# A change to a kernel

A Trainium2 kernel in raw Bass. Each change is traced through the code before it is run; then its result is given, and at the end why.

## The inputs

From the reference program:

~~~python
D_MODEL = 1024
BATCH = 1
SEQ = 1024
DEPTH = 1
MIX_WIDTH = D_MODEL
SB_HEADS = 8
SB_HEAD_DIM = 64
SB_WIDTH = SB_HEADS * SB_HEAD_DIM
SB_SCALE = SB_HEAD_DIM ** -0.5
MLA_HEADS = 4
QK_NOPE = 128
QK_ROPE = 64
V_DIM = 128
Q_LORA = 256
KV_LORA = 128
MLA_WIDTH = MLA_HEADS * V_DIM
MLA_SCALE = (QK_NOPE + QK_ROPE) ** -0.5
ROPE_BASE = 10000.0
IN_COLS = 3 * SB_WIDTH + Q_LORA + KV_LORA + QK_ROPE
D_FF = 4 * D_MODEL
BLOCK_Q = 128
NORM_EPS = 1e-6
_first_inputs = first_inputs
_narrow_inputs = first_inputs
DEPTH_2 = 2
BLOCK = 128
HEAD_DIM = 64
N_HEADS_FOX = 16
N_HEADS_DIL = 16
WIDTH_FOX = N_HEADS_FOX * HEAD_DIM
WIDTH_DIL = N_HEADS_DIL * HEAD_DIM
DIL_PATTERNS = ((128, 1), (512, 4), (2048, 16))
N_HEADS_RET = 4
RET_QK_DIM = 256
RET_V_DIM = 512
RET_CHUNK = 128
ROT_BASE = 10000.0
EPS = 1e-6
NEG = -1e30
N_EVEN = (DEPTH_2 + 1) // 2
N_ODD = DEPTH_2 // 2
EVEN_IN = 4 * WIDTH_FOX + N_HEADS_FOX + 4 * WIDTH_DIL
EVEN_MIX = WIDTH_FOX + WIDTH_DIL
f32 = jnp.float32
def setup_inputs(seed=0):
    out = dict(first_inputs(seed))
    for name, value in second_inputs(seed + 1).items():
        if name != "x":
            out[name + "_2"] = value
    return out
def setup_inputs(seed=0):
    import zlib
    import numpy as np
    out = dict(_drawn_inputs(seed))
    spreads = {}
    factors = {'even_norm_2': 8.0, 'even_b_f_2': 3.947, 'odd_norm_2': 64.0, 'final_norm_2': 7.38}
    for name, (base, spread) in spreads.items():
        noise = np.random.default_rng([zlib.crc32(name.encode()), seed]).standard_normal(out[name].shape)
        drawn = base * np.exp(spread * noise) if base else spread * noise
        out[name] = __import__('jax').numpy.asarray(drawn.astype(out[name].dtype))
    for name, factor in factors.items():
        out[name] = (out[name] * factor).astype(out[name].dtype)
    return out
~~~

## The kernel

This version passes the check below. Parts that the changes do not touch are left out, as marked.

~~~python
from contextlib import ExitStack
import numpy as np
import concourse.bass as bass
from concourse import mybir
ALU = mybir.AluOpType
ACT = mybir.ActivationFunctionType
F32 = mybir.dt.float32
FR = mybir.dt.float32r
BF16 = mybir.dt.bfloat16
I32 = mybir.dt.int32
P = 128
SEQ = 1024
D = 1024
KT = D // P
TT = SEQ // P
HALF = 512
# ... lines 17 to 20 left out
MLA_HEADS, NOPE, ROPE, V_DIM = 4, 128, 64, 128
Q_LORA, KV_LORA = 256, 128
MLA_SCALE = (NOPE + ROPE) ** -0.5
LATENT_COLS = 2 * MLA_HEADS * (NOPE + ROPE) + MLA_HEADS * (NOPE + V_DIM)
# ... lines 25 to 28 left out
PAIRS = HEADS // 2
DIL_BASE = 4 * WIDTH + HEADS
RET_HEADS, RET_QK, RET_V = 4, 256, 512
# ... lines 32 to 39 left out
        self.sem = sem
        self.base = 0
    def at(self, v):
        return v + self.base
    def close(self, counts):
        self.base += counts
def shape_tables():
# ... lines 47 to 58 left out
    decay = np.where(late >= 0, gamma[:, None, None] ** np.maximum(late, 0)[None], 0.0) * RET_QK ** -0.5
# ... lines 60 to 65 left out
def program(nc, x, positions, attn_norm_g, w_in, q_a_norm_g, w_q_b, kv_a_norm_g, w_kv_b, sb_out_norm_g,
# ... lines 67 to 72 left out
        def sb(name, shape, dt=F32):
            return ctx.enter_context(nc.sbuf_tensor(f"{stage}_{name}", shape, dt))
        return sb
    sb0 = allocator(top, "all")
    ps = top.enter_context(nc.psum_tensor("ps", [P, 8, HALF], F32))
# ... lines 78 to 80 left out
    stored = sem("stored")
# ... lines 82 to 84 left out
    ln_done = sem("ln_done")
    root = sem("root")
    newton = sem("newton")
    normed = sem("normed")
# ... lines 89 to 97 left out
    dense_out = sem("dense_out")
    added = sem("added")
    doubled = sem("doubled")
    split_hi = sem("split_hi")
    split_lo = sem("split_lo")
# ... lines 103 to 107 left out
    v_out_dve = sem("v_out_dve")
    scores_ready = sem("scores_ready")
# ... lines 110 to 118 left out
    y_turned = sem("y_turned")
    y_out = sem("y_out")
# ... lines 121 to 123 left out
    decayed = sem("decayed")
    pv_done = sem("pv_done")
# ... lines 126 to 145 left out
    YT = nc.dram_tensor("scratch_yt", [2 * PAIRS, P, SEQ], F32).ap()
# ... lines 147 to 149 left out
    UH = sb0("u_hi", [P, KT, SEQ], FR)
    UL = sb0("u_lo", [P, KT, SEQ], FR)
# ... lines 152 to 217 left out
        sb = allocator(ctx, stage)
# ... lines 219 to 367 left out
        def __init__(self, sb, slots, base=None):
# ... lines 369 to 384 left out
    def w_split(pool, w, it, per, u, loads=1, fresh=False):
# ... lines 386 to 427 left out
    def product(dst, lhs, rhs, first, last, opens=False):
        (lh, ll), (rh, rl) = lhs, rhs
        ins = nc.tensor.matmul(dst, lh, rh, start=first, stop=False)
        if opens:
            ins.then_inc(w_used.sem, 1)
        nc.tensor.matmul(dst, lh, rl, start=False, stop=False)
        return nc.tensor.matmul(dst, ll, rh, start=False, stop=last)
# ... lines 435 to 477 left out
    def stick_stage(stage, rounds, weight, bases, w):
        ctx = ExitStack()
        sb = allocator(ctx, stage)
# ... lines 481 to 485 left out
        V = sb("v", [P, 2, TT, P])
# ... lines 487 to 511 left out
        def index(long, c):
            if long:
                return 2 * c - 1 if c else 0
            return 2 * c + 2 if c + 1 < NCY else 2 * NCY - 1
# ... lines 516 to 540 left out
        with block:
# ... lines 542 to 590 left out
            def _(pe):
# ... lines 592 to 610 left out
                def scores(long, c):
# ... lines 612 to 621 left out
                    S, at, n = scores_of(long, c), slice(qt * P, qt * P + P), width(long, c)
                    for c0 in range(0, n, HALF):
                        c1 = max(min(c0 + HALF, n), c0 + 2 * P)
# ... lines 625 to 778 left out
            def _(dve):
# ... lines 780 to 789 left out
                def later(long, c):
                    n, z, r, i = width(long, c), soft_of(long, c), later_of(long, c), index(long, c)
                    S = scores_of(long, c)[:, 0:n]
# ... lines 793 to 846 left out
    def even_stage(stage, kinds, rounds, weight, bases, b_f, w, after):
        ctx = ExitStack()
        sb = allocator(ctx, stage)
# ... lines 850 to 855 left out
        GT, GE = sb("gT", [P, SEQ]), sb("ge", [P, SEQ])
# ... lines 857 to 869 left out
        yT = sb("yT", [P, SEQ])
# ... lines 871 to 879 left out
        S = [ps[:, 0:2, :].rearrange("p b c -> p (b c)"), ps[:, 2:4, :].rearrange("p b c -> p (b c)")]
# ... lines 881 to 920 left out
        with block:
# ... lines 922 to 952 left out
            def _(pool):
# ... lines 954 to 991 left out
                nc.gpsimd.tensor_tensor(f_lo, f_raw.rearrange("p (b c) -> p b c", c=HALF), f_hi.bitcast(F32),
                                        ALU.subtract).then_inc(forget_w.sem, 1)
# ... lines 994 to 1001 left out
                for u in range(w.slots):
# ... lines 1003 to 1006 left out
                    nc.gpsimd.tensor_tensor(w.lo[:, u, :], w.raw[:, u, :], w.hi[:, u, :].bitcast(F32),
                                            ALU.subtract).then_inc(w_lo.sem, 1)
            @block.tensor
            def _(pe):
# ... lines 1011 to 1023 left out
                def turn_v(pair, g, bank):
                    if g == 0:
                        pe.wait_ge(dense_out.sem, dense_out.at(ND * pair + 6))
# ... lines 1027 to 1030 left out
                def scores(kind, pair, g, i, more):
                    s = HALF_TILES * g + i
                    hh, qt = s // TT, s % TT
                    if qt == 0:
                        pe.wait_ge(split_hi.sem, split_hi.at(6 * pair + 3 * hh + 3))
                        pe.wait_ge(split_lo.sem, split_lo.at(4 * pair + 2 * hh + 2))
                    if pair_starts(pair, s):
                        pe.wait_ge(scores_taken.sem, scores_taken.at(NS * pair + s - 1))
                    if qt in (4, 5) and hh == 0:
                        pe.wait_ge(dense_out.sem, dense_out.at(ND * pair + {4: 6, 5: 7}[qt]))
                        if qt == 4:
                            pe.wait_ge(v_out_dve.sem, v_out_dve.at(2 * pair + 2))
                    if qt in (4, 5) and hh == 1 and more:
                        pe.wait_ge(dense_out.sem, dense_out.at(ND * (pair + 1) + {4: 2, 5: 3}[qt]))
                    at = slice(qt * P, qt * P + P)
                    n = (qt + 1) * P
                    for c0 in range(0, n, HALF):
                        c1 = max(min(c0 + HALF, n), c0 + 2 * P)
# ... lines 1049 to 1054 left out
                    last.then_inc(scores_ready.sem, 1)
                def turn(pair, n, more):
# ... lines 1057 to 1059 left out
                    if n == 0:
                        pe.wait_ge(v_out_dve.sem, v_out_dve.at(2 * pair + 2))
# ... lines 1062 to 1082 left out
                def attend(kind, nxt, it, left):
                    for n in range(NP):
# ... lines 1085 to 1087 left out
                        if n in V_AT and nxt:
                            g = V_AT[n]
                            if g:
                                pe.wait_ge(v_out_dve.sem, v_out_dve.at(2 * (it + 1) + 1))
# ... lines 1092 to 1097 left out
                        for e in eighths_at(n) if nxt else ():
                            half = e // 4
                            if e % 4 == 0:
                                if HALF_BANK[half] == 7:
                                    before = {0: 0, 3: 1, 4: 4, 7: 5}[half]
                                    pe.wait_ge(dense_out.sem, dense_out.at(ND * (it + 1) + before))
# ... lines 1104 to 1121 left out
                for n in range(ND):
                    if n == 4:
                        forget()
                    if n >= 4:
                        pe.wait_ge(dense_out.sem, dense_out.at(n - 3))
# ... lines 1127 to 1130 left out
                pe.wait_ge(dense_out.sem, dense_out.at(ND))
# ... lines 1132 to 1137 left out
            def _(act):
                act.dma_start(dilated[:], tables["dilated"]).then_inc(gain_in.sem, 16)
                def take_half(pair, n, bank):
                    u, half = n // 2, n % 2
                    act.wait_ge(dense_done.sem, dense_done.at(ND * pair + n + 1))
                    nc.scalar.activation(NEXT[u][:, half * HALF:(half + 1) * HALF], ps[:, bank, :], ACT.Copy,
                                         scale=SB_DIM ** -0.5 if u == 0 else 1.0).then_inc(dense_out.sem, 1)
                def free(pair, n):
                    if n in (0, 2):
                        act.wait_ge(split_lo.sem, split_lo.at(4 * pair))
# ... lines 1148 to 1154 left out
                def split_of(pair, hh, i):
                    src, dst = ((QN, QHL), (KN, KHH), (KN, KHH))[i]
                    out_rows = main(1 - hh) if i == 2 else main(hh)
                    nc.scalar.activation(dst[out_rows, hh, :], src[main(hh), :], ACT.Copy).then_inc(split_hi.sem, 1)
                def v_hi(pair, g, bank):
# ... lines 1160 to 1165 left out
                    nc.scalar.activation(VS1[:, at, SB_DIM:P], rows[:, :, SB_DIM:P], ACT.Copy).then_inc(v_out_act.sem, 1)
                def gate(pair, i):
                    if i == 0:
                        act.wait_ge(dense_out.sem, dense_out.at(ND * pair + ND))
# ... lines 1170 to 1196 left out
                def part_out(pair, g):
# ... lines 1198 to 1200 left out
                    nc.scalar.activation(part[main(hh), :], O[main(1 - hh), :], ACT.Copy).then_inc(part_done.sem, 1)
                def store(it, G):
# ... lines 1203 to 1206 left out
                    act.wait_ge(y_out.sem, y_out.at(2 * of + G + 1))
                    act.dma_start(YT[bass.ds(of, 1), :, at].rearrange("a p t -> (a p) t"),
                                  yT[:, at]).then_inc(y_stored[G].sem, 16)
                def attend(kind, nxt, it, left):
                    for n in range(NP):
# ... lines 1212 to 1232 left out
                        if n in SPLIT_ACT and nxt:
                            hh, i = SPLIT_ACT[n]
                            if i == 0:
                                act.wait_ge(scores_ready.sem, scores_ready.at(NS * it + TT * (hh + 1)))
                            elif i == 1:
                                act.wait_ge(dense_out.sem, dense_out.at(ND * (it + 1) + 4))
# ... lines 1239 to 1257 left out
                for hh in range(2):
                    for i in range(3):
                        if hh == 0 and i == 0:
                            act.wait_ge(dense_out.sem, dense_out.at(4))
# ... lines 1262 to 1272 left out
                act.dma_start(NC, f_sum).then_inc(stored.sem, 16)
# ... lines 1274 to 1277 left out
                act.wait_ge(stored.sem, stored.at(16))
# ... lines 1279 to 1287 left out
            def _(dve):
                def gate(pair, i):
                    if i == 0:
                        dve.wait_ge(gate_exp.sem, gate_exp.at(4 * pair + 3))
                        nc.vector.scalar_tensor_tensor(out=GE[:], in0=GN[:], scalar=0.0, in1=GE[:], op0=ALU.min,
                                                       op1=ALU.subtract).then_inc(gate_step.sem, 1)
                    else:
                        dve.wait_ge(gate_exp.sem, gate_exp.at(4 * pair + 4))
                        nc.vector.tensor_tensor(GT[:], GN[:], GE[:], ALU.mult).then_inc(gate_step.sem, 1)
                def split_of(pair, hh, i):
                    m, o = main(hh), main(1 - hh)
                    if i == 0:
                        dve.wait_ge(split_hi.sem, split_hi.at(6 * pair + 3 * hh + 1))
                        ins = nc.vector.tensor_tensor(QHL[o, hh, :], QN[m, :], QHL[m, hh, :].bitcast(F32),
                                                      ALU.subtract)
                    else:
                        dve.wait_ge(split_hi.sem, split_hi.at(6 * pair + 3 * hh + 2))
                        ins = nc.vector.tensor_tensor(KLO[m, hh, :], KN[m, :], KHH[m, hh, :].bitcast(F32),
                                                      ALU.subtract)
                    ins.then_inc(split_lo.sem, 1)
                def v_lo(pair, g, bank):
# ... lines 1309 to 1313 left out
                    nc.vector.tensor_tensor(VS1[:, at, 0:SB_DIM], rows[:, :, SB_DIM:P],
                                            VS1[:, at, SB_DIM:P].bitcast(F32), ALU.subtract).then_inc(v_out_dve.sem, 1)
                def bounded(kind, pair, g, i):
# ... lines 1317 to 1326 left out
                    dve.wait_ge(scores_ready.sem, scores_ready.at(NS * pair + s + 1))
# ... lines 1328 to 1353 left out
                def gated(it, G):
# ... lines 1355 to 1360 left out
                    nc.vector.tensor_tensor(yT[:, at], yT[:, at], GT[:, at], ALU.mult).then_inc(y_out.sem, 1)
# ... lines 1362 to 1393 left out
                nc.vector.tensor_scalar(f_neg, f_z, fb[:, 0:1], -1.0, ALU.add, ALU.mult).then_inc(forget_dve.sem, 1)
# ... lines 1395 to 1440 left out
    def low_stage(stage, weight, C, KR, RC, RS, kept, load_after):
        ctx = ExitStack()
        sb = allocator(ctx, stage)
        w = Weights(sb, 5, kept)
        c0 = 3 * SB_WIDTH
# ... lines 1446 to 1465 left out
        with block:
# ... lines 1467 to 1481 left out
            def _(pe):
                w_open_pe(pe, w, opening=False)
                for u in range(5):
                    w_arrived(pe, w, 0, 5, u)
                    for half in range(2):
                        n = 2 * u + half
                        if n >= 6:
                            pe.wait_ge(dense_out.sem, dense_out.at(n - 5))
                        dense_unit(w, u, ps[:, n % 6, :], half).then_inc(dense_done.sem, 1)
                pe.wait_ge(dense_out.sem, dense_out.at(6))
# ... lines 1492 to 1499 left out
            def _(act):
# ... lines 1501 to 1504 left out
                for n in range(6):
                    u, half = n // 2, n % 2
                    act.wait_ge(dense_done.sem, dense_done.at(n + 1))
                    nc.scalar.activation(CT[:, u, half * HALF:half * HALF + HALF], ps[:, n % 6, :], ACT.Copy)\
                        .then_inc(dense_out.sem, 1)
                for t in range(TT):
                    act.wait_ge(turned.sem, turned.at(t + 1))
                    nc.scalar.activation(C[:, t, :], ps[:, 6 + t % 2, 0:3 * P], ACT.Copy).then_inc(hi_done.sem, 1)
# ... lines 1513 to 1572 left out
    def latent_weights(raw, WH, WL, XH, XL):
# ... lines 1574 to 1579 left out
        def split(pool):
            nc.gpsimd.tensor_copy(WH, raw).then_inc(step_pool.sem, 1)
            pool.wait_ge(step_pool.sem, step_pool.at(1))
            nc.gpsimd.tensor_tensor(WL, raw, WH.bitcast(F32), ALU.subtract).then_inc(step_pool.sem, 1)
# ... lines 1584 to 1595 left out
    def heads_stage(stage, CH, CL, WH, WL, XH, XL, KR, RC, RS, QR, TR, QN, KN, QRP, KRH, KRL, V):
# ... lines 1597 to 1606 left out
        for it in range(2):
# ... lines 1608 to 1617 left out
        def wait_taken(engine, n):
# ... lines 1619 to 1621 left out
            else:
                engine.wait_ge(dense_out.sem, dense_out.at(PLAIN.index(n) + 1))
# ... lines 1624 to 1626 left out
        with block:
# ... lines 1628 to 1650 left out
            def _(act):
                nc.scalar.activation(KRH, KR[:], ACT.Copy).then_inc(split_hi.sem, 1)
                def take(n):
# ... lines 1654 to 1658 left out
                    nc.scalar.activation(dst, ps[:, n % BANKS, :], ACT.Copy).then_inc(dense_out.sem, 1)
                for it in range(2):
                    own = [n for n in PLAIN if JOBS[n][0] != "v" and JOBS[n][1] // 2 == it]
                    for i, n in enumerate(own):
                        take(n)
                        if i in (3, 5):
                            hh = i // 4
                            act.wait_ge(rot_step.sem, rot_step.at(6 * it + 6))
                            nc.scalar.activation(QRP[main(hh), 2 * it + hh, :], QR[main(hh), :], ACT.Copy)\
                                .then_inc(split_hi.sem, 1)
# ... lines 1669 to 1672 left out
            def _(dve):
                dve.wait_ge(split_hi.sem, split_hi.at(1))
                nc.vector.tensor_tensor(KRL, KR[:], KRH.bitcast(F32), ALU.subtract).then_inc(split_lo.sem, 1)
                for it in range(2):
                    if it:
                        dve.wait_ge(split_hi.sem, split_hi.at(3))
                        dve.wait_ge(split_lo.sem, split_lo.at(3))
# ... lines 1680 to 1693 left out
                    for hh in range(2):
                        dve.wait_ge(split_hi.sem, split_hi.at(1 + 2 * it + hh + 1))
                        nc.vector.tensor_tensor(QRP[main(1 - hh), 2 * it + hh, :], QR[main(hh), :],
                                                QRP[main(hh), 2 * it + hh, :].bitcast(F32), ALU.subtract)\
                            .then_inc(split_lo.sem, 1)
# ... lines 1699 to 1703 left out
    def latent_stage(stage, QN, KN, QRP, KRH, KRL, V, rows, x, g_sb):
        ctx = ExitStack()
        sb = allocator(ctx, stage)
# ... lines 1707 to 1731 left out
        def index(long, c):
            if long:
                return 2 * c - 1 if c else 0
            return 2 * c + 2 if c + 1 < NCY else 2 * NCY - 1
# ... lines 1736 to 1757 left out
        with block:
# ... lines 1759 to 1766 left out
            def _(pe):
                def scores(long, c):
                    before = c - 1
                    if before >= 0:
                        pe.wait_ge(scores_taken.sem, scores_taken.at(index(long, before) + 1))
                    h, qt = c // CYCLES, tile_of(long, c)
                    S, at, n = scores_of(long), slice(qt * P, qt * P + P), width(long, c)
                    for c0 in range(0, n, HALF):
                        c1 = max(min(c0 + HALF, n), c0 + 2 * P)
                        nc.tensor.matmul(S[:, c0:c1], QN[:, h, at], KN[:, h, c0:c1], start=True, stop=False)
                    for c0 in range(0, n, HALF):
                        c1 = max(min(c0 + HALF, n), c0 + 2 * P)
                        nc.tensor.matmul(S[:, c0:c1], QRP[:, h, at], KRH[:, c0:c1], start=False, stop=False)
                        last = nc.tensor.matmul(S[:, c0:c1], QRP[:, h, at], KRL[:, c0:c1], start=False, stop=True)
                    last.then_inc(scores_ready.sem, 1)
                def turn(h):
                    long, c, js = blocks_of(h)
                    if js[0] == 0:
                        pe.wait_ge(probs_ready.sem, probs_ready.at(index(long, c) + 1))
                    if h >= 2:
                        evicted(pe, h - 2)
                    for i, j in enumerate(js):
# ... lines 1789 to 1791 left out
                def weigh(h):
# ... lines 1793 to 1798 left out
                    for i, j in enumerate(js):
                        last = nc.tensor.matmul(to, PT[:, h % RING, i * P:i * P + P],
                                                V[:, j, head * V_DIM:(head + 1) * V_DIM], start=j == 0, stop=j == qt)
                    last.then_inc(av_done.sem, 1)
                def turn_x(t):
                    pe.wait_ge(normed.sem, normed.at(t + 1))
# ... lines 1805 to 1825 left out
            def _(act):
                def probs(long, c):
                    s = column(long, c)
                    p = probs_of(long, c)
                    act.wait_ge(bound_ready.sem, bound_ready.at(index(long, c) + 1))
                    nc.scalar.activation(p, p, ACT.Exp, scale=MLA_SCALE, bias=nb[:, s], accum_out=tot[:, s])\
                        .then_inc(probs_ready.sem, 1)
                def probs_out(h):
# ... lines 1834 to 1838 left out
                    nc.scalar.activation(PT[:, h % RING, 0:n], T[h % 2][:, 0:n], ACT.Copy)\
# ... lines 1840 to 1846 left out
                def hi_of(t):
                    act.wait_ge(turned.sem, turned.at(t + 1))
                    nc.scalar.activation(UH[:, 0:W // P, t * P:t * P + P], TURN.rearrange("p (k c) -> p k c", c=P),
                                         ACT.Copy).then_inc(hi_done.sem, 1)
# ... lines 1851 to 1870 left out
            def _(dve):
                def bounded(long, c):
                    s, n, i, qt = column(long, c), width(long, c), index(long, c), tile_of(long, c)
                    if c >= 2:
                        dve.wait_ge(probs_turned.sem, probs_turned.at(3 * (c - 2) + (2 if long else 3)))
                    dve.wait_ge(scores_ready.sem, scores_ready.at(i + 1))
# ... lines 1877 to 1882 left out
                    nc.vector.tensor_scalar(nb[:, s], top_[:, s], -MLA_SCALE, None, ALU.mult)\
                        .then_inc(bound_ready.sem, 1)
                def inverse(long, c):
                    s = column(long, c)
                    dve.wait_ge(probs_ready.sem, probs_ready.at(index(long, c) + 1))
# ... lines 1888 to 1895 left out
                def rows_out(c):
                    head = c // CYCLES
                    dve.wait_ge(av_done.sem, av_done.at(3 * c + 3))
                    for long in (LONG, SHORT):
                        dve.wait_ge(inverse_ready.sem, inverse_ready.at(index(long, c) + 1))
                        at = 0 if long else V_DIM
                        last = nc.vector.tensor_scalar(
                            rows[:, tile_of(long, c), head * V_DIM:(head + 1) * V_DIM], O[c % 2][:, at:at + V_DIM],
                            inv[:, column(long, c)], None, ALU.mult)
                    last.then_inc(head_out.sem, 1)
                def scale(t):
                    if t >= 2:
                        dve.wait_ge(turned.sem, turned.at(t - 1))
                    nc.vector.scalar_tensor_tensor(out=xn[:, t % 2, :], in0=x[:, t, :], scalar=r[:, t:t + 1],
                                                   in1=gains[:], op0=ALU.mult, op1=ALU.mult).then_inc(normed.sem, 1)
                def lo_of(t):
                    dve.wait_ge(hi_done.sem, hi_done.at(t + 1))
                    at = (slice(None), slice(0, W // P), slice(t * P, t * P + P))
                    nc.vector.tensor_tensor(UL[at], TURN.rearrange("p (k c) -> p k c", c=P), UH[at].bitcast(F32),
                                            ALU.subtract).then_inc(lo_done.sem, 1)
# ... lines 1916 to 1921 left out
                for h in range(3 * NCY):
                    c, k = divmod(h, 3)
                    if k == 0:
                        if c and exists(c + 1):
                            inverse(LONG, c + 1)
                        if c == TT - 1:
                            dve.wait_ge(squares.sem, squares.at(TT))
                            nc.vector.tensor_scalar(v, ss, 1.0 / W, EPS, ALU.mult, ALU.add).then_inc(mean_sq.sem, 1)
# ... lines 1930 to 1954 left out
        for m in (normed, turned, hi_done, lo_done):
            m.close(TT)
        for m in (scores_ready, scores_taken, bound_ready, probs_ready, inverse_ready):
# ... lines 1958 to 1964 left out
    def out_stage(stage, ktiles, weight, residual, X, from_dram, w, ahead):
        ctx = ExitStack()
        sb = allocator(ctx, stage)
        per = ktiles // 2
        if from_dram:
            MH = sb("y_hi", [P, ktiles - KT, SEQ], FR)
            ML = sb("y_lo", [P, ktiles - KT, SEQ], FR)
# ... lines 1972 to 1976 left out
        with block:
# ... lines 1978 to 1984 left out
            def _(pe):
                if not ahead:
                    w_open_pe(pe, w)
                for it in range(2):
                    for u in range(per):
                        w_arrived(pe, w, it, per, u)
                        for kk in range(2):
# ... lines 1992 to 1996 left out
                            for t in range(TT):
# ... lines 1998 to 2000 left out
                                last = product(ps[:, t, :], (yh[:, t * P:t * P + P], yl[:, t * P:t * P + P]), rhs,
# ... lines 2002 to 2005 left out
            def _(act):
                def y_load(k):
                    if k >= 2:
                        act.wait_ge(lo_done.sem, lo_done.at(k - 1))
                    act.dma_start(yraw[:, k % 2, :], YT[k, :, :]).then_inc(y_raw[k % 2].sem, 16)
                if from_dram:
                    y_load(0)
                    for k in range(ktiles):
# ... lines 2014 to 2016 left out
                        nc.scalar.activation(y(k)[0], yraw[:, k % 2, :], ACT.Copy).then_inc(hi_done.sem, 1)
# ... lines 2018 to 2020 left out
            def _(dve):
                dve.sem_inc(added.sem, TT)
                if from_dram:
                    for k in range(ktiles):
                        dve.wait_ge(hi_done.sem, hi_done.at(k + 1))
                        nc.vector.tensor_tensor(y(k)[1], yraw[:, k % 2, :], y(k)[0].bitcast(F32), ALU.subtract)\
                            .then_inc(lo_done.sem, 1)
                with dve.Fori(0, 2) as it:
                    for t in range(TT):
                        dve.wait_ge(dense_done.sem, dense_done.at(TT * it + t + 1))
                        dve.wait_ge(tile_in[t // 2].sem, tile_in[t // 2].at(16))
                        x_at = X[:, t, bass.ds(it * HALF, HALF)]
# ... lines 2033 to 2044 left out
    def mlp_stage(stage, up, down, h, w):
        ctx = ExitStack()
        sb = allocator(ctx, stage)
# ... lines 2048 to 2050 left out
        XH = sb("hid_hi", [P, GT_, SEQ], FR)
        XL = sb("hid_lo", [P, GT_, SEQ], FR)
# ... lines 2053 to 2055 left out
        with block:
# ... lines 2057 to 2063 left out
            def _(pe):
                for it in range(rounds):
# ... lines 2066 to 2072 left out
                    for half in range(2):
                        first = GT_ + 2 * half
                        for t0 in range(0, TT, 4):
                            for k in range(GT_):
# ... lines 2077 to 2082 left out
                                for t in range(t0, t0 + 4):
                                    if k == 0:
                                        pe.wait_ge(added.sem, added.at(16 * it + half * TT + t + 1))
                                    at = slice((k % 2) * HALF, (k % 2 + 1) * HALF)
                                    opens = (t == 0 and k == 0) or (t == TT - 4 and k == 2)
                                    last = product(ps[:, 4 + t % 4, :],
                                                   (XH[:, k, t * P:t * P + P], XL[:, k, t * P:t * P + P]),
                                                   (w.hi[:, s, at], w.lo[:, s, at]), k == 0, k == GT_ - 1, opens)
                                    if k == GT_ - 1:
                                        last.then_inc(pv_done.sem, 1)
# ... lines 2093 to 2103 left out
            def _(dve):
                dve.sem_inc(added.sem, 4)
                with dve.Fori(0, rounds) as it:
                    for n in range(8):
                        u, half = n // 2, n % 2
                        at = slice(half * HALF, half * HALF + HALF)
# ... lines 2110 to 2112 left out
                        nc.vector.tensor_tensor(XL[:, u, at], B[:, n % 2, :], XH[:, u, at].bitcast(F32),
                                                ALU.subtract).then_inc(lo_done.sem, 1)
                    for half in range(2):
                        for t in range(TT):
                            m = 16 * it + half * TT + t
                            dve.wait_ge(pv_done.sem, pv_done.at(m + 1))
# ... lines 2119 to 2124 left out
        pv_done.close(16 * rounds)
        ctx.close()
    def retention_stage(stage, weight, w):
        ctx = ExitStack()
        sb = allocator(ctx, stage)
        per = 12
        NV = RET_V // P
        Q = sb("q", [P, 2, SEQ])
        K = sb("k", [P, 2, SEQ])
        COS = sb("cos", [P, SEQ])
# ... lines 2135 to 2146 stand in the diff
        S = [ps[:, 0:2, :].rearrange("p b c -> p (b c)"), ps[:, 2:4, :].rearrange("p b c -> p (b c)")]
        block = nc.Block()
        with block:
            @block.sync
            def _(sp):
                sp.dma_start(COS[:], tables["ret_cos"]).then_inc(gain_in.sem, 16)
                sp.dma_start(SIN[:], tables["ret_sin"]).then_inc(gain_in.sem, 16)
# ... lines 2154 to 2158 left out
            def _(pe):
                def narrow(it, u):
                    w_arrived(pe, w, it, per, u)
                    s, a = u % w.slots, u % 2
                    for parity in range(2):
                        for half in range(2):
                            dst = ps[:, 4 * (u // 2) + 2 * parity + half, :]
                            at = slice(half * HALF, half * HALF + HALF)
                            for kk in range(4):
                                k = 4 * a + kk
                                wc = slice(kk * RET_QK + parity, (kk + 1) * RET_QK, 2)
                                last = product(dst, (w.hi[:, s, wc], w.lo[:, s, wc]), (UH[:, k, at], UL[:, k, at]),
# ... lines 2171 to 2174 left out
                for it in range(RET_HEADS):
                    for u in range(1, 4):
                        if it and u == 2:
                            pe.wait_ge(y_out.sem, y_out.at(TT * it))
                        narrow(it, u)
                    def values(u):
                        w_arrived(pe, w, it, per, u)
                        s = u % w.slots
                        for kk in range(2):
                            k = 2 * (u - 4) + kk
                            rhs = (w.hi[:, s, kk * RET_V:(kk + 1) * RET_V], w.lo[:, s, kk * RET_V:(kk + 1) * RET_V])
                            for t in TOKENS:
                                if k == 0:
                                    pe.wait_ge(rot_step.sem, rot_step.at(24 * it + 12 * (t // 4) + 6 * (t % 2) + 4))
                                at = slice(t * P, t * P + P)
                                last = product(ps[:, t, :], (UH[:, k, at], UL[:, k, at]), rhs, k == 0, k == KT - 1,
                                               kk == 0 and t == 0)
                                if k == KT - 1:
                                    last.then_inc(dense_done.sem, 1)
                    def wide(u):
# ... lines 2195 to 2201 stand in the diff
                    for u in range(8, 12):
                        wide(u)
                    def scores(j):
                        if j < 2:
# ... lines 2206 to 2217 stand in the diff
                        if i >= 2:
                            pe.wait_ge(y_out.sem, y_out.at(TT * it + i - 1))
                        for c in range(NV):
                            last = nc.tensor.transpose(ps[:, 4 + i % 2, c * P:c * P + P],
                                                       YN[:, i % 2, c * P:c * P + P], ident[:])
                        last.then_inc(y_turned.sem, 1)
# ... lines 2224 to 2238 stand in the diff
                        if i >= 1:
                            turn_y(i - 1)
                    if it + 1 < RET_HEADS:
                        narrow(it + 1, 0)
                    turn_y(TT - 1)
            @block.scalar
            def _(act):
                with act.Fori(0, RET_HEADS) as it:
                    act.dma_start(DEC[:], tables["decay"][bass.ds(it, 1), :, :].rearrange("a p c -> (a p) c"))\
# ... lines 2248 to 2254 stand in the diff
                            act.wait_ge(dense_done.sem, dense_done.at(24 * it + 8 + n + 1))
                            nc.scalar.activation(GT[:, j, half * HALF:(half + 1) * HALF], ps[:, n - 8, :], ACT.Copy)\
                                .then_inc(dense_out.sem, 1)
                        c = 4 * (NV * it + j)
                        act.wait_ge(dense_out.sem, dense_out.at(16 * it + 8 + 2 * j + 2))
                        if j:
                            act.wait_ge(gate_step.sem, gate_step.at(2 * (NV * it + j)))
                        nc.scalar.activation(GE[:], GT[:, j, :], ACT.Abs).then_inc(gate_exp.sem, 1)
                        act.wait_ge(gate_exp.sem, gate_exp.at(c + 1))
                        nc.scalar.activation(GE[:], GE[:], ACT.Exp, scale=-1.0).then_inc(gate_exp.sem, 1)
                        act.wait_ge(gate_exp.sem, gate_exp.at(c + 2))
# ... lines 2266 to 2279 stand in the diff
            def _(dve):
                dve.wait_ge(gain_in.sem, gain_in.at(32))
                with dve.Fori(0, RET_HEADS) as it:
                    for i, dst in enumerate((Q, K)):
                        for half in range(2):
                            m = 2 * i + half
                            at = slice(half * HALF, half * HALF + HALF)
# ... lines 2287 to 2290 left out
                            nc.vector.tensor_tensor(dst[:, 0, at], even, COS[:, at], ALU.mult)\
                                .then_inc(rot_step.sem, 1)
                            nc.vector.tensor_tensor(tmp[:, 0, :], odd, SIN[:, at], ALU.mult).then_inc(rot_step.sem, 1)
                            nc.vector.tensor_tensor(dst[:, 1, at], even, SIN[:, at], ALU.mult)\
                                .then_inc(rot_step.sem, 1)
                            nc.vector.tensor_tensor(tmp[:, 1, :], odd, COS[:, at], ALU.mult).then_inc(rot_step.sem, 1)
                            dve.wait_ge(rot_step.sem, rot_step.at(24 * it + 6 * m + 2))
                            nc.vector.tensor_tensor(dst[:, 0, at], dst[:, 0, at], tmp[:, 0, :], ALU.subtract)\
                                .then_inc(rot_step.sem, 1)
                            dve.wait_ge(rot_step.sem, rot_step.at(24 * it + 6 * m + 4))
                            nc.vector.tensor_tensor(dst[:, 1, at], dst[:, 1, at], tmp[:, 1, :], ALU.add)\
                                .then_inc(rot_step.sem, 1)
                    def gate(j):
                        c = NV * it + j
                        dve.wait_ge(gate_exp.sem, gate_exp.at(4 * c + 3))
                        nc.vector.scalar_tensor_tensor(out=GE[:], in0=GT[:, j, :], scalar=0.0, in1=GE[:], op0=ALU.min,
                                                       op1=ALU.subtract).then_inc(gate_step.sem, 1)
# ... lines 2308 to 2330 stand in the diff
                        c = TT * it + i
                        dve.wait_ge(pv_done.sem, pv_done.at(c + 1))
                        nc.vector.bn_stats(st[:, 0:6], o).then_inc(stats_done.sem, 1)
                        dve.wait_ge(stats_done.sem, stats_done.at(3 * c + 1))
                        dve.sem_inc(dve_go.sem, 1)
                        nc.vector.bn_aggr(st[:, 6:8], st[:, 0:6]).then_inc(stats_done.sem, 1)
                        dve.wait_ge(stats_done.sem, stats_done.at(3 * c + 2))
                        nc.vector.tensor_scalar(st[:, 8:9], st[:, 7:8], EPS, None, ALU.add).then_inc(stats_done.sem, 1)
                        if i + 2 < TT:
                            decay(i + 2)
                        v, r, q = st[:, 8:9], st[:, 10:11], st[:, 11:12]
                        dve.wait_ge(root.sem, root.at(c + 1))
                        nc.vector.tensor_tensor(q, r, r, ALU.mult).then_inc(newton.sem, 1)
                        dve.wait_ge(newton.sem, newton.at(4 * c + 1))
                        nc.vector.tensor_tensor(q, q, v, ALU.mult).then_inc(newton.sem, 1)
                        dve.wait_ge(newton.sem, newton.at(4 * c + 2))
                        nc.vector.tensor_scalar(q, q, -0.5, 1.5, ALU.mult, ALU.add).then_inc(newton.sem, 1)
                        dve.wait_ge(newton.sem, newton.at(4 * c + 3))
                        nc.vector.tensor_tensor(r, r, q, ALU.mult).then_inc(newton.sem, 1)
                        dve.wait_ge(newton.sem, newton.at(4 * c + 4))
                        if i >= 2:
# ... lines 2352 to 2357 stand in the diff
        w_close(w, RET_HEADS, per)
        R_ = RET_HEADS
        gain_in.close(32)
        table_in.close(16 * R_)
        dense_done.close(24 * R_)
        dense_out.close(16 * R_)
# ... lines 2364 to 2370 stand in the diff
        stored.close(16 * R_)
        ctx.close()
    def weights_for(stage, slots, base=None):
        ctx = ExitStack()
        return ctx, Weights(allocator(ctx, stage), slots, base)
    bases = [SB_WIDTH, 0, 2 * SB_WIDTH]
    even_bases = [[i * WIDTH for i in range(4)], [DIL_BASE + i * WIDTH for i in range(4)]]
# ... lines 2378 to 2388 left out
    WH, WL = (U[:, 0:3, :].rearrange("p a b -> p (a b)")[:, 0:LATENT_COLS] for U in (UH, UL))
# ... lines 2390 to 2395 left out
    load_raw, split_raw = latent_weights(raw, WH, WL, XH, XL)
# ... lines 2397 to 2399 left out
    V = sbm("v", [P, TT, MLA_HEADS * V_DIM])
    with nc.sbuf_tensor("c_hi", [P, 3, SEQ], FR) as CH, nc.sbuf_tensor("c_lo", [P, 3, SEQ], FR) as CL:
# ... lines 2402 to 2404 left out
        heads_stage("heads", CH, CL, WH, WL, XH, XL, KR, RC, RS, QR, TR[:, 0:HALF], QN, KN, QRP, KRH, KRL, V)
    latent_stage("mla", QN, KN, QRP, KRH, KRL, V, X[:, :, SB_WIDTH:], X[:, :, 0:SB_WIDTH], flat(sb_out_norm_g))
# ... lines 2407 to 2449 left out
~~~

## The check

Each version is built for the chip and then run in the instruction-level simulator with its race detector on. The run must end, and the outputs must be finite and agree with the reference within bounds. A version can fail by a data race, a semaphore race, a deadlock, NaN or inf, wrong values, a read of memory that it has not written, or a refusal by the build. The simulator fills memory that was never written with NaN and refuses most reads of bytes that still belong to an earlier tile.

## Change 1, to the kernel above

~~~diff
--- before.py
+++ after.py
@@ -2135,12 +2135,11 @@
         SIN = sb("sin", [P, SEQ])
         tmp = sb("tmp", [P, 2, HALF])
         TOKENS = (0, 2, 1, 3, 4, 6, 5, 7)
-        V = sb("v", [P, TT, RET_V])
+        VH, VL = sb("v_hi", [P, TT, RET_V], FR), sb("v_lo", [P, TT, RET_V], FR)
         GT = sb("gT", [P, NV, SEQ])
         GE = sb("ge", [P, SEQ])
-        yT = sb("yT", [P, NV, SEQ])
-        off = [sum((TT - i) * P for i in range(j)) for j in range(TT + 1)]
-        PA = sb("weights", [P, off[TT]])
+        WH, WL = sb("weights_hi", [P, 2, SEQ], FR), sb("weights_lo", [P, 2, SEQ], FR)
+        DS = sb("decayed", [P, 2, SEQ])
         DEC = sb("decay", [P, SEQ])
         YN = sb("yn", [P, 2, RET_V])
         stat = sb("stat", [P, TT, 12])
@@ -2195,7 +2194,7 @@
                         w_arrived(pe, w, it, per, u)
                         for half in range(2):
                             n = 2 * (u - 8) + half
-                            pe.wait_ge(dense_out.sem, dense_out.at(16 * it + TOKENS.index(n) + 1))
+                            pe.wait_ge(v_out_dve.sem, v_out_dve.at(TT * it + TOKENS.index(n) + 1))
                             dense_unit(w, u, ps[:, n, :], half, half == 0).then_inc(dense_done.sem, 1)
                     for u in range(4, 8):
                         values(u)
@@ -2206,12 +2205,12 @@
                             pe.wait_ge(dense_out.sem, dense_out.at(16 * it + 8 + 2 * j + 2))
                         else:
                             pe.wait_ge(decayed.sem, decayed.at(TT * it + j - 1))
-                        n = (TT - j) * P
-                        for c0 in range(0, n, HALF):
-                            c1 = min(c0 + HALF, n)
+                        at = slice(j * P, j * P + P)
+                        for d in range(j + 1):
+                            key = slice((j - d) * P, (j - d) * P + P)
                             for i in range(2):
-                                last = nc.tensor.matmul(S[j % 2][:, c0:c1], K[:, i, j * P:j * P + P],
-                                                        Q[:, i, j * P + c0:j * P + c1], start=i == 0, stop=i == 1)
+                                last = nc.tensor.matmul(S[j % 2][:, d * P:d * P + P], K[:, i, key], Q[:, i, at],
+                                                        start=i == 0, stop=i == 1)
                         last.then_inc(scores_ready.sem, 1)
                     def turn_y(i):
                         pe.wait_ge(normed.sem, normed.at(TT * it + i + 1))
@@ -2224,15 +2223,15 @@
                     scores(0)
                     scores(1)
                     for i in range(TT):
-                        pe.wait_ge(decayed.sem, decayed.at(TT * it + i + 1))
+                        pe.wait_ge(split_lo.sem, split_lo.at(TT * it + i + 1))
                         if i == 0:
                             pe.wait_ge(dense_out.sem, dense_out.at(16 * it + 16))
                         if i >= 2:
                             pe.wait_ge(normed.sem, normed.at(TT * it + i - 1))
-                        for j in range(i + 1):
-                            at = off[j] + (i - j) * P
-                            last = nc.tensor.matmul(ps[:, 6 + i % 2, :], PA[:, at:at + P], V[:, j, :],
-                                                    start=j == 0, stop=j == i)
+                        for d in range(i + 1):
+                            at = slice(d * P, d * P + P)
+                            last = product(ps[:, 6 + i % 2, :], (WH[:, i % 2, at], WL[:, i % 2, at]),
+                                           (VH[:, i - d, :], VL[:, i - d, :]), d == 0, d == i)
                         last.then_inc(pv_done.sem, 1)
                         if i + 2 < TT:
                             scores(i + 2)
@@ -2248,7 +2247,8 @@
                         .then_inc(table_in.sem, 16)
                     for i, t in enumerate(TOKENS):
                         act.wait_ge(dense_done.sem, dense_done.at(24 * it + 8 + i + 1))
-                        nc.scalar.activation(V[:, t, :], ps[:, t, :], ACT.Copy).then_inc(dense_out.sem, 1)
+                        nc.scalar.activation(VH[:, t, :], ps[:, t, :], ACT.Copy).then_inc(dense_out.sem, 1)
+                    act.wait_ge(stored.sem, stored.at(16 * it))
                     for j in range(NV):
                         for half in range(2):
                             n = 8 + 2 * j + half
@@ -2266,14 +2266,24 @@
                         nc.scalar.activation(GE[:], GE[:], ACT.Ln, bias=1.0).then_inc(gate_exp.sem, 1)
                         act.wait_ge(gate_step.sem, gate_step.at(2 * (NV * it + j) + 1))
                         nc.scalar.activation(GE[:], GE[:], ACT.Exp).then_inc(gate_exp.sem, 1)
+                    def weights_hi(i):
+                        n = (i + 1) * P
+                        act.wait_ge(decayed.sem, decayed.at(TT * it + i + 1))
+                        if i >= 2:
+                            act.wait_ge(pv_done.sem, pv_done.at(TT * it + i - 1))
+                        nc.scalar.activation(WH[:, i % 2, 0:n], DS[:, i % 2, 0:n], ACT.Copy).then_inc(split_hi.sem, 1)
+                    weights_hi(0)
+                    weights_hi(1)
                     for i in range(TT):
                         st = stat[:, i, :]
                         act.wait_ge(stats_done.sem, stats_done.at(3 * (TT * it + i) + 3))
                         nc.scalar.activation(st[:, 9:10], st[:, 8:9], ACT.Ln).then_inc(ln_done.sem, 1)
                         act.wait_ge(ln_done.sem, ln_done.at(TT * it + i + 1))
                         nc.scalar.activation(st[:, 10:11], st[:, 9:10], ACT.Exp, scale=-0.5).then_inc(root.sem, 1)
+                        if i + 2 < TT:
+                            weights_hi(i + 2)
                     act.wait_ge(y_out.sem, y_out.at(TT * it + TT))
-                    act.dma_start(YT[bass.ds(it * NV, NV), :, :].rearrange("a p t -> p a t"), yT[:])\
+                    act.dma_start(YT[bass.ds(it * NV, NV), :, :].rearrange("a p t -> p a t"), GT[:])\
                         .then_inc(stored.sem, 16)
                 act.wait_ge(stored.sem, stored.at(16 * RET_HEADS))
             @block.vector
@@ -2308,23 +2318,33 @@
                         dve.wait_ge(gate_exp.sem, gate_exp.at(4 * c + 4))
                         nc.vector.tensor_tensor(GT[:, j, :], GT[:, j, :], GE[:], ALU.mult)\
                             .then_inc(gate_step.sem, 1)
+                    for i, t in enumerate(TOKENS):
+                        dve.wait_ge(dense_out.sem, dense_out.at(16 * it + i + 1))
+                        nc.vector.tensor_tensor(VL[:, t, :], ps[:, t, :], VH[:, t, :].bitcast(F32), ALU.subtract)\
+                            .then_inc(v_out_dve.sem, 1)
                     for j in range(NV - 1):
                         gate(j)
                     dve.wait_ge(table_in.sem, table_in.at(16 * it + 16))
-                    def decay(j):
-                        n = (TT - j) * P
-                        dve.wait_ge(scores_ready.sem, scores_ready.at(TT * it + j + 1))
-                        nc.vector.tensor_tensor(PA[:, off[j]:off[j] + n], S[j % 2][:, 0:n], DEC[:, 0:n], ALU.mult)\
+                    def decay(i):
+                        n = (i + 1) * P
+                        dve.wait_ge(scores_ready.sem, scores_ready.at(TT * it + i + 1))
+                        nc.vector.tensor_tensor(DS[:, i % 2, 0:n], S[i % 2][:, 0:n], DEC[:, 0:n], ALU.mult)\
                             .then_inc(decayed.sem, 1)
+                    def weights_lo(i):
+                        n = (i + 1) * P
+                        dve.wait_ge(split_hi.sem, split_hi.at(TT * it + i + 1))
+                        nc.vector.tensor_tensor(WL[:, i % 2, 0:n], DS[:, i % 2, 0:n], WH[:, i % 2, 0:n].bitcast(F32),
+                                                ALU.subtract).then_inc(split_lo.sem, 1)
                     def gated_out(i):
                         at = slice(i * P, i * P + P)
                         dve.wait_ge(y_turned.sem, y_turned.at(TT * it + i + 1))
-                        nc.vector.tensor_tensor(yT[:, :, at], ps[:, 4 + i % 2, :].rearrange("p (v c) -> p v c", c=P),
+                        nc.vector.tensor_tensor(GT[:, :, at], ps[:, 4 + i % 2, :].rearrange("p (v c) -> p v c", c=P),
                                                 GT[:, :, at], ALU.mult).then_inc(y_out.sem, 1)
                     decay(0)
+                    weights_lo(0)
                     decay(1)
+                    weights_lo(1)
                     gate(NV - 1)
-                    dve.wait_ge(stored.sem, stored.at(16 * it))
                     for i in range(TT):
                         st = stat[:, i, :]
                         o = ps[:, 6 + i % 2, :]
@@ -2352,6 +2372,8 @@
                             dve.wait_ge(y_turned.sem, y_turned.at(TT * it + i - 1))
                         nc.vector.tensor_scalar(YN[:, i % 2, :], o, st[:, 6:7], r, ALU.subtract, ALU.mult)\
                             .then_inc(normed.sem, 1)
+                        if i + 2 < TT:
+                            weights_lo(i + 2)
                         if i >= 1:
                             gated_out(i - 1)
                     gated_out(TT - 1)
@@ -2364,7 +2386,7 @@
         rot_step.close(24 * R_)
         gate_exp.close(4 * NV * R_)
         gate_step.close(2 * NV * R_)
-        for m in (scores_ready, decayed, pv_done, ln_done, root, normed, y_turned, y_out):
+        for m in (v_out_dve, split_hi, split_lo, scores_ready, decayed, pv_done, ln_done, root, normed, y_turned, y_out):
             m.close(TT * R_)
         stats_done.close(3 * TT * R_)
         newton.close(4 * TT * R_)
~~~

### Trace

1. The diff, in order.
 - Buffers: `V` becomes `VH`, `VL` (FR, 8x512). `yT`, `off`, `PA` go. `WH`, `WL` (FR, 2x1024) and `DS` (F32, 2x1024) come.
 - PE `wide`: the wait moves from `dense_out` to `v_out_dve.at(TT*it + TOKENS.index(n) + 1)`.
 - PE `scores(j)`: `j` becomes the query tile, with blocks d = 0..j at columns d*128 of `S[j % 2]`.
 - PE weighting: waits on `split_lo`, then uses `product` with `WH/WL` and `VH/VL` into bank 6 + i%2.
 - ACT: writes `VH`, gains a `stored` wait before the gates, adds `weights_hi`, and stores `GT`.
 - DVE: adds the `VL` loop, a new `decay`, `weights_lo`, and an in-place `GT` in `gated_out`. The `stored` wait goes.
 - Closes: `v_out_dve`, `split_hi`, `split_lo` by TT*R_ = 32.

2. Space. Removed bytes per partition: `V` 16384, `yT` 16384, `PA` 36*128*4 = 18432, together 51200. Added: `VH`+`VL` 32768, `WH`+`WL` 16384, `DS` 8192, together 57344. Growth is 6144. The slot count of `w` and lines 152 to 217 are left out, so no total can be formed.

3. Decay table. Previously, column c of key block j stood for query j*128 + c, so the lag was c - p. Now block d holds key block i-d against query block i, with lag d*128 + c - p, which is the same `DEC[:, 0:n]`. For i = 7, n = 1024, two banks of S. In the weighting, block d of `WH` meets `VH[:, i - d, :]`, the right key tile. The values agree.

4. PSUM flags in `scores`. Could `start=i == 0` of block d = 1 spoil block d = 0 in the same bank? It clears bits and not data, as the Trainium skill's PSUM page says, and block 0 has already run its stop matmul. No later matmul adds to block 0, so nothing is lost.

5. V path. ACT increments `dense_out` after `VH[:, t, :]`. DVE waits `dense_out.at(16 * it + i + 1)`, reads bank t, and increments `v_out_dve`. PE writes bank n only after `v_out_dve` reaches TOKENS.index(n) + 1: for n = 0 that is 1, for n = 1 it is 3, for n = 7 it is 8. The reads of ACT and DVE on a bank are ordered, and the PE write comes after both. Eight increments a trip match the close of 32.

6. GT reuse. Next trip, ACT first writes `GT` after `stored.at(16 * it)`: 16 for it = 1, which is the full count of the first store. The store itself waits `y_out.at(TT*it + TT)`. The removed DVE `stored` wait guarded `yT`; DVE now touches `GT` in trip it + 1 only behind `gate_exp`, which ACT raises after its own wait. This is closed by `act.wait_ge(stored.sem, stored.at(16 * it))`.

7. The ring of two for `DS`, `WH`, `WL`. `decay(2)` in loop i = 0 overwrites `DS[0]` after `pv_done` 1. That needs `split_lo` 1, which comes after `weights_lo(0)`, itself after `split_hi` 1. `weights_hi(2)` waits `pv_done.at(1)`, so product 0 has read `WH[0]`. For i = 7 it waits `pv_done.at(6)`, and tile 5 is done. Buffers are safe where the order can be reached.

8. Now the interleaving at the head of the trip, it = 0. DVE issues, in order: rotation, the `VL` loop, `gate(0)`, `gate(1)`, `gate(2)`, the `table_in` wait, `decay(0)`, `weights_lo(0)`, `decay(1)`, `weights_lo(1)`, `gate(3)`. `weights_lo(0)` opens with `dve.wait_ge(split_hi.sem, split_hi.at(TT * it + i + 1))`, that is split_hi at 1. Who raises it?

9. Within this stage only ACT's `weights_hi` does: `.then_inc(split_hi.sem, 1)`. ACT issues, in order: the eight `VH` copies, the `stored` wait (0), then the whole `for j in range(NV)` loop with j = 0, 1, 2, 3, and only then `weights_hi(0)`, `weights_hi(1)`.

10. Does ACT's loop need anything from DVE's `gate(3)`? Inside the loop body, after Ln, stands `act.wait_ge(gate_step.sem, gate_step.at(2 * (NV * it + j) + 1))`. With it = 0, j = 3 that is 7. `gate(j)` on DVE gives two increments: one on the `scalar_tensor_tensor`, one on the multiply into `GT`. After gates 0, 1 and 2 the count is 6. The close `2 * NV * R_` = 32 over four trips is 8 a trip, so no other source adds. The seventh increment is the first instruction of DVE's `gate(3)`.

11. The cycle: ACT waits for gate_step 7. DVE raises it in `gate(NV - 1)`, queued behind `weights_lo(0)`, which waits for split_hi 1. ACT raises that in `weights_hi(0)`, queued behind the gate_step wait. Could a queue pass its blocked wait? The Trainium skill's TensorE page gives ACT and DVE strict FIFO queues, and both waits stand in their own engine's stream. Before the change DVE's `decay(0)`, `decay(1)` needed only `scores_ready` and `table_in`, neither of which hangs on ACT's end of the gate loop, so `gate(3)` was reached.

12. Could split_hi 1 come from an earlier stage's count? `at` adds `base`, and the closes move the base by each stage's counts. In this stage there is no `sem_inc` of `split_hi` in the printed lines, and its close of 32 is exactly eight `weights_hi` a trip over four trips. The wait cannot be met early.

13. The rest of PE's progress: PE reaches scores(0) and scores(1) on `dense_out` 10 and 12. Its wait `split_lo.at(1)` then never passes either, so all three engines stand still in trip 0.

14. Weighing. The buffers, banks, table and counts trace clean, and the space total is open. The ACT and DVE cycle on `gate_step` 7 against `split_hi` 1 is met on every schedule in the first head. The forecast is a deadlock in the retention stage.

Verdict before the run: it deadlocks (chance of passing: 3 in 100).

### Result

The version deadlocked.

~~~text
DeadlockException: Deadlock detected!
simulate(): machine quiescent with 7 timeline(s) still parked — deadlock:
  Core 0: DVE waits for ACT, ACT waits for DVE.
  The program has branches, so an instruction said to be still to come may never run.
  Core 0: DVE is stuck at I-28233 (TensorTensor, kernel.py:2336): split_hi (Sem130) is 117 and must be >= 118. ACT I-27934 (Activation, kernel.py:2274) would add 1, but comes 2 instructions after I-27928, where ACT is stuck; 7 more instructions would add to it.
  Core 0: ACT is stuck at I-27928 (Activation, kernel.py:2268): gate_step (Sem134) is 38 and must be >= 39. DVE I-28192 (TensorScalarPtr, kernel.py:2316) adds 1 on each pass of its loop, and DVE is stuck in that loop at I-28233; 7 more instructions would add to it.
  Core 0: PL is stuck at I-24266 (EventSemaphore, just before kernel.py:392): w_used (Sem125) is 116 and must be >= 117. PE I-25184 (Matmult, kernel.py:430) would add 1, but comes 214 instructions after I-24949, where PE is stuck; 52 more instructions would add to it.
  Core 0: SP is stuck at I-30103 (FusedRegOps, just before kernel.py:380): w_lo (Sem124) is 202 and must be >= 203. PL I-24125 (TensorTensor, kernel.py:394) adds 1 on each pass of its loop, and PL is stuck in that loop at I-24266; 30 more instructions would add to it.
  Core 0: PE is stuck at I-24949 (EventSemaphore, just before kernel.py:430): split_lo (Sem131) is 77 and must be >= 78. DVE I-28233 (TensorTensor, kernel.py:2336) would add 1, but DVE is stuck at it; 7 more instructions would add to it.
~~~

## Trying a fix

Steps 8 to 11 found it: DVE's split_hi (117, needs 118) is `weights_lo(0)` ahead of `gate(NV - 1)`; ACT's gate_step (38, needs 39) is step 10's seventh count. DVE must issue `gate(NV - 1)` before either `weights_lo`; PE's split_lo wait at 77 only follows.

~~~diff
--- before.py
+++ after.py
@@ -2342,8 +2342,8 @@
                                                 GT[:, :, at], ALU.mult).then_inc(y_out.sem, 1)
                     decay(0)
+                    decay(1)
+                    gate(NV - 1)
                     weights_lo(0)
-                    decay(1)
                     weights_lo(1)
-                    gate(NV - 1)
                     for i in range(TT):
                         st = stat[:, i, :]
~~~

With `gate(NV - 1)` first, ACT leaves its gate loop and raises split_hi twice, so `weights_lo(0)` and `weights_lo(1)` can run. `decay(1)` fills the other half of `DS`, and `decay(2)` still follows pv_done 1. In the loop, `decay(i + 2)` precedes the root wait and `weights_hi(i + 2)` needs only decayed and pv_done, so no second cycle appears. Counts and space are unchanged. What remains is a race or value fault that the deadlock hid. Chance of passing: 88 in 100.

The patched version passed the check.

The run confirms that the new order removes the cycle and that nothing hidden behind it fails this check; no chip ran it. The patch cures the fault and keeps the whole split. "DVE must issue" in the cause is too strong: `weights_hi(0)` and `weights_hi(1)`, both placed before ACT's j = 3 pass and after j = 2, would also break the cycle (not run). Moving `weights_hi(0)` alone would not, because `weights_lo(1)` would still wait for split_hi 2 ahead of `gate(NV - 1)`.

## Why change 1 failed

The deciding rule is in the code plus the Trainium skill's TensorE page, which makes the ACT and DVE queues strict FIFO: a blocked wait holds everything behind it. Before the change, DVE waited on nothing between `gate(NV - 2)` and `gate(NV - 1)` that ACT raised later than the j = 2 gate, so the last gate was always reached. A chip would hang the same way (not run).

The trace in hindsight. The forecast was right, and steps 8 to 11 decided it. Step 13 placed PE's stop correctly.

Step 2 left the space total open because lines were left out. The run reaching this stage settles that the build accepted the buffers. Steps 3 to 7, on the decay table, the PSUM flags, the V path, `GT` reuse and the rings of two, are supported by the patched version, which changes only the order of the calls before the loop and passed. Step 12 rests on closes that are partly left out. The message agrees with it, since `split_hi` stood one short when DVE stopped.

To carry over. When a change adds a wait on another engine's result in the middle of a queue, list what that engine must pass before its increment, and check that none of it needs an instruction queued behind the new wait.
